# A change to a kernel

A Trainium2 kernel in Tile. Each change is traced through the code before it is run; then its result is given, and at the end why.

## The inputs

From the reference program:

~~~python
D_MODEL = 4096
BATCH = 1
SEQ = 256
DEPTH = 1
CHUNK = 64
GMLP_BLOCK = 128
GMLP_WIDTH = D_MODEL // 2
GMLP_GROUP_DIM = 128
GMLP_GROUPS = GMLP_WIDTH // GMLP_GROUP_DIM
DN_WIDTH = D_MODEL // 2
DN_HEAD_DIM = 128
DN_HEADS = DN_WIDTH // DN_HEAD_DIM
CONV_WIDTH = 4
NORM_EPS = 1e-6
IN_SIZES = (GMLP_WIDTH, GMLP_WIDTH, GMLP_WIDTH, 3 * DN_WIDTH, DN_WIDTH, DN_HEADS, DN_HEADS, D_MODEL, D_MODEL)
N_IN_COLS = 3 * GMLP_WIDTH + 4 * DN_WIDTH + 2 * DN_HEADS + 2 * D_MODEL
kernel_name = "hybrid_gmlp_gated_deltanet_trunk"
_first_inputs = setup_inputs
_narrow_inputs = setup_inputs
~~~

The reference program's inputs, by name, type and shape:

~~~text
x: float32 [1, 256, 4096]
norm_g: float32 [1, 4096]
w_in: float32 [1, 4096, 22560]
conv_w: float32 [1, 4, 6144]
a_log: float32 [1, 16]
dt_bias: float32 [1, 16]
dn_norm_g: float32 [1, 128]
ln_g: float32 [1, 2048]
ln_b: float32 [1, 2048]
w_s: float32 [1, 16, 128, 128]
b_s: float32 [1, 16, 128]
w_br_gmlp: float32 [1, 2048, 4096]
w_br_dn: float32 [1, 2048, 4096]
w_out: float32 [1, 4096, 4096]
final_g: float32 [4096]
~~~

## The kernel

This version passes the check below. Parts that the changes do not touch are left out, as marked.

~~~python
from contextlib import ExitStack
import numpy as np
import concourse.bass as bass
import concourse.tile as tile
from concourse import mybir
from concourse._compat import with_exitstack
F32 = mybir.dt.float32
F32R = mybir.dt.float32r
AF = mybir.ActivationFunctionType
ALU = mybir.AluOpType
AX = mybir.AxisListType
PSUM = bass.MemoryType.PSUM
DRAM = bass.MemoryType.DRAM
P = 128
S = 256
D = 4096
KT = D // P
W = D // 2
NC = 512
EPS = 1e-6
U0, V0, ZG0, Q0, K0, VV0, ZD0, BA0, GG0, GD0 = (
    0, 2048, 4096, 6144, 8192, 10240, 12288, 14336, 14368, 18464)
KPD = 2
LEAD = 3
BLK = 64
# ... lines 26 to 35 stand in the diff
    V, A, T, G = nc.vector, nc.scalar, nc.tensor, nc.gpsimd
    cst = ctx.enter_context(tc.tile_pool(name="cst", bufs=1))
    xtp = ctx.enter_context(tc.tile_pool(name="xtp", bufs=1))
    wp = ctx.enter_context(tc.tile_pool(name="wp", bufs=4))
    dr = ctx.enter_context(tc.tile_pool(name="dr", bufs=1, space=DRAM))
    pm = ctx.enter_context(tc.tile_pool(name="pm", bufs=6, space=PSUM))
    ps = ctx.enter_context(tc.tile_pool(name="ps", bufs=2, space=PSUM))
    def bank():
        return ps.tile([P, 512], F32, name="side")
    ng = cst.tile([P, KT], F32, name="ng")
# ... lines 46 to 48 left out
    wz = wp.tile([P, KPD, NC], F32R, name="wl")[:, 0]
    V.memset(wz.bitcast(F32), 0.0)
    wb = bank()
    for _ in range(WARM):
        T.matmul(wb, lhsT=wz[:, 0:P], rhs=wz, start=True, stop=True)
    xs = [xtp.tile([P, 2, 4, S], F32R, name=f"xs{k}") for k in range(KT // 4)]
# ... lines 55 to 60 left out
    rstd = cst.tile([P, 2], F32, name="rstd")
    dng = cst.tile([P, P], F32, name="dng")
    alog = cst.tile([P, 16], F32, name="alog")
    dtb = cst.tile([P, 16], F32, name="dtb")
# ... lines 65 to 73 left out
    sgs = [dr.tile([P, 2, NC], F32, name=f"sgs{c}") for c in range(16)]
    V.memset(ones, 1.0)
    V.memset(half, -0.5)
    def after(tiles, src):
        for x in tiles:
            G.tensor_copy(x, src[0:x.shape[0]])
    def rs(out, in_, n):
        G.tensor_tensor(out=out, in0=in_, in1=half[:, 0:n], op=ALU.pow)
    lanes = [[], []]
    wait = [0, 0]
    def step():
        for i, q in enumerate(lanes):
            if wait[i] > 0:
                wait[i] -= 1
                continue
            while q:
                try:
                    n = next(q[0])
                    wait[i] = (n or 1) - 1
                    break
                except StopIteration:
                    q.pop(0)
    def drain(only=None):
        while any(q for i, q in enumerate(lanes) if only is None or i in only):
            step()
    def done_by():
        drain()
    def heads(b):
        return b.rearrange("p (h e) -> p h e", h=4)
    def turn(dst, src, tmp):
        V.transpose(out=tmp, in_=src)
# ... lines 105 to 116 left out
    def fetch(job, k, apart=False):
        raw = wp.tile([P, KPD, NC], F32, name="raw", bufs=5)
        src = job.w[k * P:(k + KPD) * P, job.col:job.col + NC].rearrange("(k p) c -> p k c", p=P)
        if apart:
            for kk in range(KPD):
                nc.sync.dma_start(out=raw[:, kk], in_=src[:, kk])
        else:
            nc.sync.dma_start(out=raw, in_=src)
        return raw
    def split0(raw):
        h = wp.tile([P, KPD, NC], F32R, name="wh")
        l = wp.tile([P, KPD, NC], F32R, name="wl")
        r = xraw.pop(0)
        for kk in range(KPD):
            (V.tensor_copy if kk == 0 else A.copy)(h[:, kk], raw[:, kk])
            V.tensor_tensor(out=l[:, kk], in0=raw[:, kk], in1=h[:, kk].bitcast(F32), op=ALU.subtract)
            split_xk(r, kk, kk)
        return h, l
    def split(raw, end=False):
        pool, tag = (pd, "e") if end else (wp, "")
        h = pool.tile([P, KPD, NC], F32R, name="wh" + tag, bufs=TAIL if end else 4)
        l = pool.tile([P, KPD, NC], F32R, name="wl" + tag, bufs=TAIL if end else 4)
        A.copy(h, raw)
        V.tensor_tensor(out=l, in0=raw, in1=h.bitcast(F32), op=ALU.subtract)
        return h, l
    def mms(job, k, h, l, acc, ms=(0, 1)):
        for kk in range(KPD):
            a, r = job.src(k + kk)
            f, e = k + kk == 0, k + kk == job.nk - 1
            for m in ms:
                xh = a[:, 0, r, m * P:(m + 1) * P]
                xl = a[:, 1, r, m * P:(m + 1) * P]
# ... lines 149 to 198 stand in the diff
                nc.scalar.dma_start(out=xraw[i][:, 0], in_=src[:, 0])
                nc.sync.dma_start(out=xraw[i][:, 1], in_=src[:, 1])
            else:
                nc.sync.dma_start(out=xraw[i], in_=src)
    def split_x(i):
        if i < KT // KPD:
            r = xraw.pop(i)
            for kk in range(KPD):
                split_xk(r, kk, i * KPD + kk)
    def split_xk(r, kk, k):
        g = ng[:, k:k + 1]
        h, l = xs[k // 4][:, 0, k % 4], xs[k // 4][:, 1, k % 4]
# ... lines 211 to 229 stand in the diff
                yield
                A.activation(xt, xt, AF.Square, accum_out=st[:, m * 8 + c:m * 8 + c + 1])
        yield
        ss = cst.tile([P, 2], F32, name="ss")
        V.tensor_reduce(out=ss, in_=st.rearrange("p (m c) -> p m c", m=2), axis=AX.X, op=ALU.add)
        V.tensor_scalar(out=ss, in0=ss, scalar1=1.0 / D, scalar2=EPS, op0=ALU.mult, op1=ALU.add)
        rs(rstd, ss, 2)
# ... lines 237 to 254 stand in the diff
        nc.sync.dma_start(out=dtb, in_=t["dt_bias"].partition_broadcast(P))
        yield 2
        nc.sync.dma_start(out=upr, in_=t["upr"])
        nc.sync.dma_start(out=low, in_=t["low"])
        G.memset(zz, 0.0)
        yield 4
        V.tensor_copy(lowr, low)
# ... lines 262 to 271 stand in the diff
                                 scale=rstd[:, m:m + 1], accum_out=vsum[:, m * 4 + c:m * 4 + c + 1])
                yield
                if c == 3:
                    yield from ln_gen()
# ... lines 276 to 281 stand in the diff
        V.tensor_scalar(out=mu, in0=mu, scalar1=1.0 / W, scalar2=None, op0=ALU.mult)
        for m in range(2):
            for c in range(4):
                v = vg[m][:, c * NC:(c + 1) * NC]
                V.tensor_scalar(out=v, in0=v, scalar1=mu[:, m:m + 1], scalar2=None, op0=ALU.subtract)
                j = pb.tile([P, NC], F32, name="xt", bufs=3)
                A.activation(j, v, AF.Square, accum_out=s2[:, m * 4 + c:m * 4 + c + 1])
                yield
        r = pb.tile([P, 2], F32, name="r")
        V.tensor_reduce(out=r, in_=s2.rearrange("p (m c) -> p m c", m=2), axis=AX.X, op=ALU.add)
        V.tensor_scalar(out=r, in0=r, scalar1=1.0 / W, scalar2=EPS, op0=ALU.mult, op1=ALU.add)
        r2 = pb.tile([P, 2], F32, name="r2")
        rs(r2, r, 2)
        yield 2
        for c in range(4):
            for m in range(2):
                v = vg[m][:, c * NC:(c + 1) * NC]
                V.scalar_tensor_tensor(out=v, in0=v, scalar=r2[:, m:m + 1],
                                       in1=lng[:, c * NC:(c + 1) * NC], op0=ALU.mult, op1=ALU.mult)
                V.tensor_tensor(out=v, in0=v, in1=lnb[:, c * NC:(c + 1) * NC], op=ALU.add)
                yield
# ... lines 303 to 308 stand in the diff
                for m in range(2):
                    A.activation(u[:, m], acc[m], AF.Gelu, scale=rstd[:, m:m + 1])
                yield
            lanes[0].append(gen())
        return f
# ... lines 314 to 319 stand in the diff
                yield
                u = gu.pop(c)
                for m in range(2):
                    V.tensor_tensor(out=z[:, m], in0=z[:, m], in1=u[:, m], op=ALU.mult)
                    b = bank()
                    for i in range(4):
                        g = c * 4 + i
                        T.matmul(b[:, i * P:(i + 1) * P], lhsT=wst[:, g], rhs=vg[m][:, g * P:(g + 1) * P],
                                 start=True, stop=True)
                    yield
                    for i in range(4):
                        g = c * 4 + i
                        o = z[:, m, i * P:(i + 1) * P]
                        V.scalar_tensor_tensor(out=o, in0=b[:, i * P:(i + 1) * P], scalar=bs[:, g:g + 1],
                                               in1=o, op0=ALU.add, op1=ALU.mult)
                    yield
                for m in range(2):
                    zm = heads(z[:, m])
                    yield from turn(zm, zm, pb.tile([P, 4, P], F32, name="yt", bufs=2))
                    nc.sync.dma_start(out=ygs[c][:, :, m * P:(m + 1) * P], in_=zm)
# ... lines 340 to 349 stand in the diff
        V.tensor_tensor(out=hl[:, 0:KT, 1], in0=w, in1=hl[:, 0:KT, 0].bitcast(F32), op=ALU.subtract)
        yield 2
        b = bank()
        for k in range(KT):
            T.matmul(b, lhsT=hl[:, k:k + 2].rearrange("p k e c -> p (k e c)"), rhs=xs[k // 4][:, :, k % 4],
# ... lines 355 to 361 stand in the diff
        for m in range(2):
            T.transpose(out=b[:, m * P:m * P + BLK], in_=bt[:, 0, m * P:(m + 1) * P], identity=ident[0:BLK, 0:BLK])
            T.transpose(out=b[:, m * P + BLK:(m + 1) * P], in_=bt[:, 1, m * P:(m + 1) * P],
# ... lines 365 to 395 stand in the diff
            V.tensor_scalar(out=p, in0=p, scalar1=1.0 / n, scalar2=None, op0=ALU.add)
        V.tensor_tensor(out=p, in0=p, in1=q, op=ALU.mult)
        V.scalar_tensor_tensor(out=p, in0=p, scalar=2.0, in1=zp, op0=ALU.mult, op1=ALU.add)
        for m in range(2):
            V.scalar_tensor_tensor(out=gl[:, m], in0=p[:, m], scalar=-1.0, in1=ea, op0=ALU.mult, op1=ALU.mult)
        yield
        V.tensor_copy(glh, gl)
        V.tensor_tensor(out=gll, in0=gl, in1=glh.bitcast(F32), op=ALU.subtract)
        b = bank()
        T.matmul(b[:, 0:16], lhsT=upr, rhs=gl[:, 1], start=True, stop=True)
        T.matmul(b[:, 16:32], lhsT=low, rhs=gl[:, 0], start=True, stop=True)
# ... lines 407 to 422 stand in the diff
        return a.unsqueeze(2).broadcast_to([P, 4, P])
    def done_conv(kind, g):
        c0 = {"q": 0, "k": W, "v": 2 * W}[kind] + g * NC
# ... lines 426 to 440 stand in the diff
                        nc.sync.dma_start(out=h, in_=pre[i:i + S].rearrange("(m p) c -> p m c", m=2))
                    yield 2
                    for m in range(2):
                        if i == 3:
                            V.tensor_tensor(out=x[:, m], in0=x[:, m], in1=cw, op=ALU.mult)
                        else:
                            V.tensor_tensor(out=h[:, m], in0=h[:, m], in1=cw, op=ALU.mult)
                            V.tensor_tensor(out=x[:, m], in0=x[:, m], in1=h[:, m], op=ALU.add)
                yield
                A.activation(x, x, AF.Silu)
                if kind == "v":
                    vtk[g] = x
                    return
                ss = pa.tile([P, 2, 4], F32, name="ss" + kind)
                for m in range(2):
                    sq = tmp2()
                    A.activation(sq, heads(x[:, m]), AF.Square)
                    V.tensor_reduce(out=ss[:, m], in_=sq, axis=AX.X, op=ALU.add)
                yield
                sf = ss.rearrange("p m h -> p (m h)")
                V.tensor_scalar(out=sf, in0=sf, scalar1=EPS, scalar2=None, op0=ALU.add)
                r = pa.tile([P, 2, 4], F32, name="r" + kind)
                rf = r.rearrange("p m h -> p (m h)")
                rs(rf, sf, 8)
# ... lines 465 to 471 stand in the diff
                if kind == "k":
                    ktk[g], kTs[g] = x, xT
                else:
                    qTs[g] = xT
                    lanes[1].append(dn_gen(g))
                yield
            lanes[0].append(gen())
        return f
    def done_zd(g):
        def f(acc):
            z = pa.tile([P, 2, 4, P], F32, name="zg", bufs=2)
            zgs[g] = z
            def gen():
                for m in range(2):
                    A.activation(z[:, m], acc[m].rearrange("p (h e) -> p h e", h=4), AF.Silu,
                                 scale=rstd[:, m:m + 1])
                yield
                V.tensor_tensor(out=z.rearrange("p m h e -> p (m h) e"), in0=z.rearrange("p m h e -> p (m h) e"),
                                in1=dng.unsqueeze(1).broadcast_to([P, 8, P]), op=ALU.mult)
                yield
            lanes[0].append(gen())
        return f
    def dn_gen(g):
        kT, qT, kt, vt = kTs.pop(g), qTs.pop(g), ktk.pop(g), vtk.pop(g)
# ... lines 496 to 499 left out
        for m in range(2):
            gh = pa.tile([P, 4, P], F32R, name="tmp2", bufs=4)
            gw = pa.tile([P, 4, P], F32R, name="tmp2", bufs=4)
# ... lines 503 to 530 left out
            nts.append(nt)
            ats.append(at)
        yield
        for m in range(2):
            for i in range(4):
                nc.sync.dma_start(
# ... lines 537 to 543 stand in the diff
        yield 2
        for c in range(4):
            nc.sync.dma_start(out=nl[c * SUB:(c + 1) * SUB], in_=nscr)
        yield 6
        done = 0.0
        for j in range(SUB - 1):
            n = SUB - 1 - j
            tv = tm[:, :, 0:n]
            V.tensor_tensor(out=tv, in0=xs[:, :, j:j + 1].broadcast_to([P, 8, n]),
                            in1=nl[:, j, j + 1:].unsqueeze(1).broadcast_to([P, 8, n]), op=ALU.mult)
            V.tensor_tensor(out=xs[:, :, j + 1:], in0=xs[:, :, j + 1:], in1=tv, op=ALU.subtract)
            done += 2 * (8 * n / 0.96 + 70)
            if done > (700 if lanes[0] else 1250):
# ... lines 557 to 564 stand in the diff
            nc.sync.dma_start(out=xscr[:, c * 8:(c + 1) * 8], in_=xs[c * SUB:(c + 1) * SUB])
        yield 3
        for m in range(2):
            for i in range(4):
                nc.sync.dma_start(
                    out=xts[m][i * SUB:(i + 1) * SUB, :, i * SUB:(i + 1) * SUB],
# ... lines 571 to 573 left out
        x0 = [tmp2() for _ in range(2)]
# ... lines 575 to 635 left out
        for m in range(2):
            v, xt, nt, at, o = heads(vt[:, m]), xts[m], nts[m], ats[m], os[m]
# ... lines 638 to 672 left out
        s2 = pa.tile([P, 2, 4], F32, name="s2")
# ... lines 674 to 678 left out
        V.tensor_scalar(out=s2, in0=s2, scalar1=1.0 / P, scalar2=EPS, op0=ALU.mult, op1=ALU.add)
        r = pa.tile([P, 2, 4], F32, name="r8")
        rs(r.rearrange("p m h -> p (m h)"), s2.rearrange("p m h -> p (m h)"), 8)
        yield
        zg = zgs.pop(g)
        for m in range(2):
            o = os[m]
            V.tensor_tensor(out=o, in0=o, in1=bc(r[:, m]), op=ALU.mult)
            V.tensor_tensor(out=o, in0=o, in1=zg[:, m], op=ALU.mult)
            yield
# ... lines 689 to 704 stand in the diff
    ys = {}
# ... lines 706 to 713 stand in the diff
                nc.sync.dma_start(out=yr, in_=(ygs + yds)[i])
                ys[i] = pc.tile([P, 2, 4, S], F32R, name=f"ys{i}")
                yield 2
                A.copy(ys[i][:, 0], yr)
                yield
                V.tensor_tensor(out=ys[i][:, 1], in0=yr, in1=ys[i][:, 0].bitcast(F32), op=ALU.subtract)
                yield
        lanes[1].append(gen())
    sig, part = {}, {}
    def before_br(i):
        def f():
            sig[i] = pc.tile([P, 2, NC], F32, name="sg", bufs=4)
            nc.sync.dma_start(out=sig[i], in_=sgs[i])
        return f
    def done_br(i):
        d, second = i // 2, i % 2
        def f(acc):
            s = sig.pop(i)
            def gen():
                for m in range(2):
                    V.tensor_tensor(out=s[:, m], in0=acc[m], in1=s[:, m], op=ALU.mult)
                if not second:
                    part[d] = s
                    yield
                    return
                q = part.pop(d)
                for m in range(2):
                    V.tensor_tensor(out=s[:, m], in0=s[:, m], in1=q[:, m], op=ALU.add)
                yield
                tt = pc.tile([P, 2, 4, P], F32, name="yr", bufs=1)
                for m in range(2):
                    sm, ms = heads(s[:, m]), slice(m * P, (m + 1) * P)
                    yield from turn(sm, sm, tt[:, m])
                    A.copy(xs[d][:, 0, :, ms], sm)
                    V.tensor_tensor(out=xs[d][:, 1, :, ms], in0=sm, in1=xs[d][:, 0, :, ms].bitcast(F32),
                                    op=ALU.subtract)
                    yield
            lanes[0].append(gen())
        return f
    phd = ExitStack()
    pd = None
    fin = {}
    def open_d():
# ... lines 757 to 763 stand in the diff
    xin = {}
    def before_out(c):
        def f():
            if c == 0:
                open_d()
            xin[c] = [pd.tile([P, NC], F32, name="xin", bufs=4) for _ in range(2)]
            for m in range(2):
                nc.sync.dma_start(out=xin[c][m], in_=t["x"][m * P:(m + 1) * P, c * NC:(c + 1) * NC])
            fin[c] = pd.tile([P, NC], F32, name="fg", bufs=2)
            nc.sync.dma_start(out=fin[c], in_=t["final_g"][c * NC:(c + 1) * NC].partition_broadcast(P))
        return f
    def done_out(c):
# ... lines 776 to 782 left out
        def f(acc, only=None):
            if only is not None:
                one(acc, only)
                store(only)
                return
            def gen():
                for m in range(2):
                    one(acc, m)
                yield
                if c == 6:
                    pre = fin["pre"]
                    V.tensor_reduce(out=pre, in_=fin["s"].rearrange("p (m c) -> p m c", m=2)[:, :, 0:7],
                                    axis=AX.X, op=ALU.add)
                    V.tensor_scalar(out=pre, in0=pre, scalar1=1.0 / D, scalar2=EPS, op0=ALU.mult, op1=ALU.add)
            lanes[0].append(gen())
        return f
    def store(m):
        ss = pd.tile([P, 1], F32, name="ssf", bufs=2)
        V.scalar_tensor_tensor(out=ss, in0=fin["s"][:, m * 8 + 7:m * 8 + 8], scalar=1.0 / D,
                               in1=fin["pre"][:, m:m + 1], op0=ALU.mult, op1=ALU.add)
        r = pd.tile([P, 1], F32, name="rf", bufs=2)
        rs(r, ss, 1)
        for i, (a, b) in enumerate(((0, 256), (256, 768), (768, 1280), (1280, 1792), (1792, 2304), (2304, 2816),
# ... lines 806 to 808 left out
                V.tensor_scalar(out=o, in0=o, scalar1=r, scalar2=None, op0=ALU.mult)
            else:
                A.activation(o, o, AF.Copy, scale=r)
            nc.sync.dma_start(out=t["out"][m * P:(m + 1) * P, a:b], in_=o)
    def xsrc(k):
# ... lines 814 to 847 stand in the diff
    "xT": (D, S), "x": (S, D), "norm_g": (P, KT), "w_in": (D, 22560), "conv_w": (4, 3 * W),
    "a_log": (16,), "dt_bias": (16,), "dn_norm_g": (P,), "ln_g": (W,), "ln_b": (W,),
    "w_sT": (P, 16, P), "b_sT": (P, 16), "w_br_gmlp": (W, D), "w_br_dn": (W, D), "w_out": (D, D),
    "final_g": (D,), "ident": (P, P), "upr": (P, P), "low": (P, P), "delta": (P, 8, SUB),
}
def build():
    import concourse.bacc as bacc
    nc = bacc.Bacc("TRN2", target_bir_lowering=False, num_devices=1)
    aps = {n: nc.dram_tensor(n, s, F32, kind="ExternalInput").ap() for n, s in _SHAPES.items()}
    aps["out"] = nc.dram_tensor("out", (S, D), F32, kind="ExternalOutput").ap()
# ... lines 858 to 887 left out
~~~

## The check

Each version is built for the chip and then run in the instruction-level simulator with its race detector on. The run must end, and the outputs must be finite and agree with the reference within bounds. A version can fail by a data race, a semaphore race, a deadlock, NaN or inf, wrong values, a read of memory that it has not written, or a refusal by the build. The simulator fills memory that was never written with NaN and refuses most reads of bytes that still belong to an earlier tile. Tile gives a tile its slot at its first write; tiles of one tag take their slots in the order in which the code first writes them, while other ready work may be reordered; a deadlock over slots is found when the kernel is built.

## Change 1, to the kernel above

~~~diff
--- before.py
+++ after.py
@@ -26,10 +26,19 @@
 SUB = 32
 TAIL = 5
 WARM = 9
+SEVEN = (0, 2, 4, 6, 7, 9, 11, 12, 14)
 class Job:
     def __init__(self, w, col, nk, src, done, before=None):
         self.w, self.col, self.nk, self.src = w, col, nk, src
         self.done, self.before = done, before
+class Block:
+    def __init__(self, w, col, nk, src, forms, done, before=None):
+        self.w, self.col, self.nk, self.src, self.forms = w, col, nk, src, forms
+        self.done, self.before = done, before
+class Piece:
+    def __init__(self, job, k, kind, raws, first=False, last=False, retire=()):
+        self.job, self.k, self.kind, self.raws = job, k, kind, raws
+        self.first, self.last, self.retire = first, last, retire
 @with_exitstack
 def trunk(ctx, tc, t):
     nc = tc.nc
@@ -149,50 +158,161 @@
                 T.matmul(acc[m], lhsT=xh, rhs=h[:, kk], start=f, stop=False)
                 T.matmul(acc[m], lhsT=xh, rhs=l[:, kk], start=False, stop=False)
                 T.matmul(acc[m], lhsT=xl, rhs=h[:, kk], start=False, stop=e)
+    def block_acc():
+        acc = {n: pm.tile([P, 512], F32, name="acc") for n in ("P1", "P6", "P7", "P5", "P4", "P2")}
+        acc["P3"], acc["P8"] = bank(), bank()
+        return acc
+    def plain(job, k, m):
+        a, r = job.src(k)
+        return [a[:, i, r, m * P:(m + 1) * P] for i in range(2)]
+    def quad_mms(p, h, l, acc):
+        job, q = p.job, p.k // 2
+        sm = job.forms.get(q)
+        def form(i):
+            return [sm[:, e, i] for e in range(2)]
+        def x(m, kk):
+            return plain(job, p.k + kk, m)
+        work = {
+            "a": lambda: (("P1", x(0, 0), 0),),
+            "b": lambda: (("P6", form(1), 1), ("P5", form(0), 0)),
+            "d": lambda: (("P7", form(2), 0), ("P4", x(1, 1), 1)),
+            "c": lambda: (("P2", x(0, 1), 1), ("P3", form(3), 0)),
+            "n0": lambda: (("P8", x(1, 0), 0), ("P4", x(1, 0), 1), ("P2", x(0, 0), 1), ("P3", x(0, 0), 0)),
+            "n1": lambda: (("P8", x(1, 1), 0), ("P4", x(1, 1), 1), ("P2", x(0, 1), 1), ("P3", x(0, 1), 0)),
+        }[p.kind]()
+        for name, (xh, xl), i in work:
+            job.left[name] -= 1
+            f, e = name not in job.begun, job.left[name] == 0
+            job.begun.add(name)
+            T.matmul(acc[name], lhsT=xh, rhs=h[:, i], start=f, stop=False)
+            T.matmul(acc[name], lhsT=xh, rhs=l[:, i], start=False, stop=False)
+            T.matmul(acc[name], lhsT=xl, rhs=h[:, i], start=False, stop=e)
+    def block_pieces(job):
+        out = []
+        n = job.nk // 2
+        job.left, job.begun, job.tt = {}, set(), {}
+        for q in range(n):
+            kinds = "abdc" if q in job.forms else ("n0", "n1")
+            for j, kind in enumerate(kinds):
+                out.append(Piece(job, 2 * q, kind, [(job, 2 * q), (job, 2 * q + 1)],
+                                 q == 0 and j == 0, q == n - 1 and j == len(kinds) - 1,
+                                 {"c": [(job, 2 * q), (job, 2 * q + 1)], "n0": [(job, 2 * q)],
+                                  "n1": [(job, 2 * q + 1)]}.get(kind, [])))
+                for name in {"a": ("P1",), "b": ("P6", "P5"), "d": ("P7", "P4"), "c": ("P2", "P3")}.get(
+                        kind, ("P8", "P4", "P2", "P3")):
+                    job.left[name] = job.left.get(name, 0) + 1
+        return out
+    def cut(h, l, src):
+        A.copy(h, src)
+        V.tensor_tensor(out=l, in0=src, in1=h.bitcast(F32), op=ALU.subtract)
+    def quad_split(p, raw):
+        r0, r1 = raw
+        if p.kind == "a":
+            t12 = px.tile([P, 2, NC], F32, name="tt", bufs=3)
+            t34 = px.tile([P, 2, NC], F32, name="tt", bufs=3)
+            V.tensor_tensor(out=t12[:, 0], in0=r0[:, 0], in1=r0[:, 1], op=ALU.add)
+            V.tensor_tensor(out=t12[:, 1], in0=t12[:, 0], in1=r1[:, 0], op=ALU.subtract)
+            h = px.tile([P, 1, NC], F32R, name="s2", bufs=7)
+            l = px.tile([P, 1, NC], F32R, name="s2", bufs=7)
+            cut(h, l, r0[:, 1:2])
+            V.tensor_tensor(out=t34[:, 0], in0=r0[:, 1], in1=t12[:, 1], op=ALU.subtract)
+            V.tensor_tensor(out=t34[:, 1], in0=r1[:, 1], in1=t12[:, 1], op=ALU.subtract)
+            p.job.tt[p.k] = t12, t34
+            return h, l
+        h = wp.tile([P, KPD, NC], F32R, name="wh")
+        l = wp.tile([P, KPD, NC], F32R, name="wl")
+        cut(h, l, {"b": lambda: p.job.tt[p.k][0], "d": lambda: p.job.tt.pop(p.k)[1],
+                   "c": lambda: r1, "n0": lambda: r0, "n1": lambda: r1}[p.kind]())
+        return h, l
     def stream():
-        units = [(j, k) for j in jobs for k in range(0, j.nk, KPD)]
-        raws, sp, acc, late = {}, {}, None, []
-        for i in range(len(units) + LEAD):
-            if i == 0:
-                for n in range(4):
-                    raws[n] = fetch(*units[n], n == 0)
+        pieces = []
+        for j in jobs:
+            if isinstance(j, Block):
+                pieces += block_pieces(j)
+            else:
+                for k in range(0, j.nk, KPD):
+                    pieces.append(Piece(j, k, "std", [(j, k)], k == 0, k + KPD == j.nk, [(j, k)]))
+        order = []
+        for p in pieces:
+            order += [r for r in p.raws if r not in order[-2:]]
+        raws, home, sp, acc, late = {}, {}, {}, None, []
+        room = {"wp": 5, "x": 1}
+        state = dict(got=0, made=0, pairs=0, mm=0)
+        def get(upto):
+            while state["got"] < min(upto, len(order)):
+                n = state["got"]
+                j, k = order[n]
+                quad = isinstance(j, Block)
+                where = "wp" if room["wp"] else "x" if room["x"] and quad else None
+                if where is None:
+                    return
+                if n > 3:
                     first_x(n)
-            elif i + 3 < len(units):
-                first_x(i + 3)
-                raws[i + 3] = fetch(*units[i + 3])
-            if i < len(units):
-                if i == 0:
-                    sp[i] = split0(raws.pop(i))
+                room[where] -= 1
+                home[j, k] = where
+                if not quad:
+                    raws[j, k] = fetch(j, k, n == 0)
                 else:
-                    split_x(i)
-                    sp[i] = split(raws.pop(i), i >= len(units) - TAIL)
-            n = i - LEAD
-            if n >= 0:
-                j, k = units[n]
-                if k == 0:
-                    if j.before:
-                        j.before()
-                    acc = [pm.tile([P, 512], F32, name="acc") for _ in range(2)]
-                u = sp.pop(n)
-                if n < len(units) - TAIL:
-                    mms(j, k, *u, acc)
-                    if k + KPD == j.nk:
-                        j.done(acc)
-                    step()
-                else:
-                    drain()
-                    mms(j, k, *u, acc, (0,))
-                    late.append((k, u))
+                    raw = (wp if where == "wp" else px).tile([P, KPD, NC], F32, name="raw",
+                                                             bufs=5 if where == "wp" else 1)
+                    nc.sync.dma_start(out=raw, in_=j.w[k * P:(k + 1) * P, j.col:j.col + 2 * NC].rearrange(
+                        "p (c n) -> p c n", c=2))
+                    raws[j, k] = raw
+                if n < 4:
+                    first_x(n)
+                state["got"] += 1
+        def make():
+            p = pieces[state["made"]]
+            n = order.index(p.raws[-1])
+            get(n + (4 if p.kind == "std" else 5))
+            if state["made"] == 0:
+                sp[0] = split0(raws[p.raws[0]])
+            elif p.kind == "std":
+                split_x(state["made"])
+                sp[state["made"]] = split(raws[p.raws[0]], state["made"] >= len(pieces) - TAIL)
+            else:
+                sp[state["made"]] = quad_split(p, [raws.get(r) for r in p.raws])
+            for r in p.retire:
+                raws.pop(r)
+                room[home.pop(r)] += 1
+            state["made"] += 1
+            state["pairs"] += p.kind != "a"
+        for c, p in enumerate(pieces):
+            while state["made"] < len(pieces) and (
+                    state["pairs"] < LEAD + 1 or pieces[state["made"]].kind == "a") and state["made"] <= c + 5:
+                make()
+            j = p.job
+            if p.first:
+                if j.before:
+                    j.before()
+                acc = block_acc() if isinstance(j, Block) else [pm.tile([P, 512], F32, name="acc") for _ in range(2)]
+            u = sp.pop(c)
+            if isinstance(j, Block):
+                quad_mms(p, *u, acc)
+                j.done(acc, p)
+            elif c < len(pieces) - TAIL:
+                mms(j, p.k, *u, acc)
+                if p.last:
+                    j.done(acc)
+            else:
+                drain()
+                mms(j, p.k, *u, acc, (0,))
+                late.append((p.k, u))
+            state["pairs"] -= p.kind != "a"
+            state["mm"] += {"a": 3, "b": 6, "c": 6, "d": 6}.get(p.kind, 12)
+            if state["mm"] >= 12:
+                state["mm"] -= 12
+                step()
         j.done(acc, 0)
         for k, u in late:
             mms(j, k, *u, acc, (1,))
         j.done(acc, 1)
-    phb = ExitStack()
-    pb = phb.enter_context(tc.tile_pool(name="pb", bufs=1))
+    phx = ExitStack()
+    px = phx.enter_context(tc.tile_pool(name="px", bufs=1))
     xraw = {}
     def first_x(i):
         if i < KT // KPD:
-            xraw[i] = pb.tile([P, KPD, S], F32, name="xraw", bufs=4)
+            xraw[i] = px.tile([P, KPD, S], F32, name="s2", bufs=7)
             src = t["xT"][i * KPD * P:(i + 1) * KPD * P, :].rearrange("(k p) s -> p k s", p=P)
             if i == 0:
                 nc.scalar.dma_start(out=ng, in_=t["norm_g"])
@@ -211,19 +331,13 @@
         A.activation(h, r[:, kk], AF.Copy, scale=g)
         V.scalar_tensor_tensor(out=l, in0=r[:, kk], scalar=g, in1=h.bitcast(F32),
                                op0=ALU.mult, op1=ALU.subtract)
-    lng = pb.tile([P, W], F32, name="lng")
-    lnb = pb.tile([P, W], F32, name="lnb")
-    wst = pb.tile([P, 16, P], F32, name="wst")
-    bs = pb.tile([P, 16], F32, name="bs")
-    vg = [pb.tile([P, W], F32, name=f"vg{m}") for m in range(2)]
-    vsum = pb.tile([P, 8], F32, name="vsum")
-    st = pb.tile([P, 16], F32, name="st")
+    st = px.tile([P, 16], F32, name="st")
     def norm_gen():
         yield 12
         xend = xs[KT // 4 - 1][:, 1, 3, S - 1:S].bitcast(F32)
         for m in range(2):
             for c in range(8):
-                xt = pb.tile([P, NC], F32, name="xt", bufs=3)
+                xt = px.tile([P, NC], F32, name="s2", bufs=7)
                 if m == 0 and c < 3:
                     after([xt[:, 0:1]], xend)
                 nc.sync.dma_start(out=xt, in_=t["x"][m * P:(m + 1) * P, c * NC:(c + 1) * NC])
@@ -237,18 +351,10 @@
         yield
     def const_gen():
         yield 36
-        zz = pb.tile([3, NC], F32, name="zz")
-        after([lng[:, 0:1], lnb[:, 0:1], wst[:, 0, 0:1], bs[:, 0:1], dng[:, 0:1], alog[:, 0:1], dtb[:, 0:1],
+        zz = px.tile([3, NC], F32, name="zz")
+        after([dng[:, 0:1], alog[:, 0:1], dtb[:, 0:1],
                ident[:, 0:1], upr[:, 0:1], low[:, 0:1], zz[:, 0:1]], rstd[:, 1:2])
         nc.sync.dma_start(out=ident, in_=t["ident"])
-        nc.sync.dma_start(out=lng, in_=t["ln_g"].partition_broadcast(P))
-        yield 2
-        nc.sync.dma_start(out=lnb, in_=t["ln_b"].partition_broadcast(P))
-        yield 2
-        nc.sync.dma_start(out=wst, in_=t["w_sT"])
-        yield 2
-        G.memset(wst[64:P, :, 0:64], 0.0)
-        nc.sync.dma_start(out=bs, in_=t["b_sT"])
         nc.sync.dma_start(out=dng, in_=t["dn_norm_g"].partition_broadcast(P))
         yield 2
         nc.sync.dma_start(out=alog, in_=t["a_log"].partition_broadcast(P))
@@ -262,10 +368,61 @@
         for p in pres.values():
             nc.sync.dma_start(out=p[0:3], in_=zz)
             yield
+    gforms = {q: px.tile([P, 2, 4, P], F32R, name=f"gf{q}") for q in SEVEN}
+    def sums(dst, a):
+        V.tensor_tensor(out=dst[:, 0], in0=a[:, 0, 1], in1=a[:, 1, 1], op=ALU.add)
+        V.tensor_tensor(out=dst[:, 2], in0=a[:, 0, 0], in1=a[:, 0, 1], op=ALU.subtract)
+        V.tensor_tensor(out=dst[:, 1], in0=dst[:, 0], in1=a[:, 0, 0], op=ALU.subtract)
+        V.tensor_tensor(out=dst[:, 3], in0=a[:, 1, 0], in1=dst[:, 1], op=ALU.subtract)
+    def forms_gen():
+        yield 15
+        for q in SEVEN:
+            x = xs[q // 2]
+            k0 = 2 * q % 4
+            a = px.tile([P, 2, 2, P], F32, name="s2", bufs=7)
+            f = px.tile([P, 4, P], F32, name="s2", bufs=7)
+            V.tensor_tensor(out=a.rearrange("p k m s -> p k (m s)"), in0=x[:, 0, k0:k0 + 2].bitcast(F32),
+                            in1=x[:, 1, k0:k0 + 2].bitcast(F32), op=ALU.add)
+            sums(f, a)
+            cut(gforms[q][:, 0], gforms[q][:, 1], f)
+            yield 2 if q % 4 else 1
     lanes[0].append(norm_gen())
     lanes[1].append(const_gen())
+    lanes[1].append(forms_gen())
+    phb, phv = ExitStack(), ExitStack()
+    pb = pv = None
+    late_ = {}
+    def open_v():
+        nonlocal pv
+        pv = phv.enter_context(tc.tile_pool(name="pv", bufs=1, side="right", reuse_waits="tile"))
+        late_["vg"] = [pv.tile([P, W], F32, name=f"vg{m}") for m in range(2)]
+        late_["vsum"] = pv.tile([P, 8], F32, name="vsum")
+    def open_b():
+        nonlocal pb
+        pha.close()
+        pb = phb.enter_context(tc.tile_pool(name="pb", bufs=1, reuse_waits="tile"))
+        lng, lnb = (pb.tile([P, W], F32, name=n) for n in ("lng", "lnb"))
+        wst, bs = pb.tile([P, 16, P], F32, name="wst"), pb.tile([P, 16], F32, name="bs")
+        late_.update(lng=lng, lnb=lnb, wst=wst, bs=bs)
+        nc.sync.dma_start(out=lng, in_=t["ln_g"].partition_broadcast(P))
+        yield 2
+        nc.sync.dma_start(out=lnb, in_=t["ln_b"].partition_broadcast(P))
+        yield 2
+        nc.sync.dma_start(out=wst, in_=t["w_sT"])
+        nc.sync.dma_start(out=bs, in_=t["b_sT"])
+        yield 2
+        G.memset(wst[64:P, :, 0:64], 0.0)
+        late_["open"] = True
+    def need_b():
+        while "open" not in late_:
+            step()
     def done_v(c):
         def f(acc):
+            if c == 0:
+                drain((0,))
+                phq.close()
+                open_v()
+            vg, vsum = late_["vg"], late_["vsum"]
             def gen():
                 for m in range(2):
                     A.activation(vg[m][:, c * NC:(c + 1) * NC], acc[m], AF.Gelu,
@@ -276,6 +433,9 @@
             lanes[0].append(gen())
         return f
     def ln_gen():
+        while "open" not in late_:
+            yield
+        vg, vsum, lng, lnb = (late_[n] for n in ("vg", "vsum", "lng", "lnb"))
         mu = pb.tile([P, 2], F32, name="mu")
         s2 = pb.tile([P, 8], F32, name="s2")
         V.tensor_reduce(out=mu, in_=vsum.rearrange("p (m c) -> p m c", m=2), axis=AX.X, op=ALU.add)
@@ -303,6 +463,7 @@
     gu = {}
     def done_u(c):
         def f(acc):
+            need_b()
             u = pb.tile([P, 2, NC], F32, name="gu", bufs=2)
             gu[c] = u
             def gen():
@@ -314,6 +475,7 @@
     def done_z(c):
         def f(acc):
             z = pb.tile([P, 2, NC], F32, name="zt", bufs=2)
+            vg, wst, bs = late_["vg"], late_["wst"], late_["bs"]
             def gen():
                 for m in range(2):
                     A.activation(z[:, m], acc[m], AF.Silu, scale=rstd[:, m:m + 1])
@@ -340,10 +502,10 @@
             lanes[0].append(gen())
         return f
     def ba_gen():
-        w = pb.tile([P, KT, 32], F32, name="gu", bufs=2)
+        w = pq.tile([P, KT, 32], F32, name="tok4", bufs=3)
         nc.sync.dma_start(out=w, in_=t["w_in"][:, BA0:BA0 + 32].rearrange("(k p) c -> p k c", p=P))
         yield 6
-        hl = pb.tile([P, KT + 1, 2, 32], F32R, name="bahl")
+        hl = pa.tile([P, KT + 1, 2, 32], F32R, name="big")
         V.memset(hl[:, KT].bitcast(F32), 0.0)
         A.copy(hl[:, 0:KT, 0], w)
         yield
@@ -355,7 +517,7 @@
                      start=k == 0, stop=k == KT - 1)
             if k % 4 == 3:
                 yield
-        bt = pb.tile([BLK, 2, S], F32, name="bt")
+        bt = pa.tile([BLK, 2, S], F32, name="tmp2", bufs=4)
         A.copy(bt, b[0:BLK].rearrange("p (e s) -> p e s", e=2))
         yield 2
         b = bank()
@@ -365,31 +527,31 @@
                         identity=ident[0:BLK, 0:BLK])
         yield
         bv = b[:, 0:S].rearrange("p (m c) -> p m c", m=2)
-        ba = pb.tile([P, 2, 32], F32, name="ba")
+        ba = pa.tile([P, 2, 32], F32, name="ba")
         A.copy(ba, bv[:, :, 32:64])
         V.tensor_tensor(out=ba, in0=ba, in1=bv[:, :, 64:96], op=ALU.add)
         V.tensor_tensor(out=ba, in0=ba, in1=bv[:, :, 0:32], op=ALU.add)
-        z = pb.tile([P, 2, 16], F32, name="z")
+        z = pa.tile([P, 2, 16], F32, name="z")
         for m in range(2):
             A.activation(beta[:, m], ba[:, m, 0:16], AF.Sigmoid, scale=rstd[:, m:m + 1])
             V.scalar_tensor_tensor(out=z[:, m], in0=ba[:, m, 16:32], scalar=rstd[:, m:m + 1],
                                    in1=dtb, op0=ALU.mult, op1=ALU.add)
         yield
-        zp = pb.tile([P, 2, 16], F32, name="zp")
+        zp = pa.tile([P, 2, 16], F32, name="zp")
         V.tensor_scalar(out=zp, in0=z, scalar1=0.0, scalar2=None, op0=ALU.max)
-        u = pb.tile([P, 2, 16], F32, name="u")
+        u = pa.tile([P, 2, 16], F32, name="u")
         V.scalar_tensor_tensor(out=u, in0=zp, scalar=-2.0, in1=z, op0=ALU.mult, op1=ALU.add)
         A.activation(u, u, AF.Exp)
-        ea = pb.tile([P, 16], F32, name="ea")
+        ea = pa.tile([P, 16], F32, name="ea")
         A.activation(ea, alog, AF.Exp)
         yield
-        q = pb.tile([P, 2, 16], F32, name="q")
+        q = pa.tile([P, 2, 16], F32, name="q")
         V.tensor_scalar(out=q, in0=u, scalar1=2.0, scalar2=None, op0=ALU.add)
         V.reciprocal(q, q)
         V.tensor_tensor(out=q, in0=q, in1=u, op=ALU.mult)
-        q2 = pb.tile([P, 2, 16], F32, name="q2")
+        q2 = pa.tile([P, 2, 16], F32, name="q2")
         V.tensor_tensor(out=q2, in0=q, in1=q, op=ALU.mult)
-        p = pb.tile([P, 2, 16], F32, name="p")
+        p = pa.tile([P, 2, 16], F32, name="p")
         V.tensor_scalar(out=p, in0=q2, scalar1=1.0 / 19, scalar2=1.0 / 17, op0=ALU.mult, op1=ALU.add)
         for n in (15, 13, 11, 9, 7, 5, 3, 1):
             V.tensor_tensor(out=p, in0=p, in1=q2, op=ALU.mult)
@@ -407,16 +569,19 @@
         A.activation(gam, b[:, 0:16], AF.Exp)
         A.activation(kdec, b[:, 16:32], AF.Exp)
         yield
-    pha = ExitStack()
-    pa = None
+    pha, phq = ExitStack(), ExitStack()
+    pa = pq = None
     def open_a():
-        nonlocal pa
+        nonlocal pa, pq
         done_by()
-        phb.close()
-        pa = pha.enter_context(tc.tile_pool(name="pa", bufs=1))
+        phx.close()
+        pa = pha.enter_context(tc.tile_pool(name="pa", bufs=1, reuse_waits="tile"))
+        pq = phq.enter_context(tc.tile_pool(name="pq", bufs=1, side="right", reuse_waits="tile"))
+        lanes[1].append(ba_gen())
+    dn_done = [0]
     kTs, qTs, ktk, vtk, zgs = {}, {}, {}, {}, {}
     def tok4():
-        return pa.tile([P, 2, NC], F32, name="tok4", bufs=4)
+        return pq.tile([P, 2, NC], F32, name="tok4", bufs=3)
     def tmp2():
         return pa.tile([P, 4, P], F32, name="tmp2", bufs=4)
     def bc(a):
@@ -426,15 +591,17 @@
         pre = pres[kind, g]
         def f(acc):
             def gen():
+                while dn_done[0] < g - 1:
+                    yield
                 x = (tok4() if kind == "q" else
-                     pa.tile([P, 2, NC], F32, name=kind + "tok", bufs=2 if kind == "v" else 1))
+                     pa.tile([P, 2, NC], F32, name=kind + "tok", bufs=2))
                 for m in range(2):
                     A.activation(x[:, m], acc[m], AF.Copy, scale=rstd[:, m:m + 1])
                 yield
                 nc.sync.dma_start(out=pre[3:].rearrange("(m p) c -> p m c", m=2), in_=x)
                 yield
                 for i in (3, 0, 1, 2):
-                    cw = pa.tile([P, NC], F32, name="cw", bufs=2)
+                    cw = pq.tile([P, NC], F32, name="cw", bufs=2)
                     nc.sync.dma_start(out=cw, in_=t["conv_w"][i, c0:c0 + NC].partition_broadcast(P))
                     if i < 3:
                         h = tok4()
@@ -465,7 +632,7 @@
                 if kind == "q":
                     G.tensor_scalar(out=rf, in0=rf, scalar1=float(P) ** -0.5, scalar2=None, op0=ALU.mult)
                 yield 2
-                xT = pa.tile([P, 4, S], F32, name=kind + "T")
+                xT = pa.tile([P, 4, S], F32, name=kind + "T", bufs=2)
                 for m in range(2):
                     V.tensor_tensor(out=heads(x[:, m]), in0=heads(x[:, m]), in1=bc(r[:, m]), op=ALU.mult)
                     yield from turn(xT[:, :, m * P:(m + 1) * P], heads(x[:, m]), tmp2())
@@ -537,7 +704,7 @@
                     out=nscr.rearrange("(m i h) a b -> m i a h b", m=2, i=4)[m, i],
                     in_=nts[m][i * SUB:(i + 1) * SUB, :, i * SUB:(i + 1) * SUB])
             yield
-        nl = pa.tile([P, SUB, SUB], F32, name="nl")
+        nl = pa.tile([P, SUB, SUB], F32, name="big")
         xs = pa.tile([P, 8, SUB], F32, name="xs")
         tm = pa.tile([P, 8, SUB], F32, name="tm")
         nc.sync.dma_start(out=xs, in_=t["delta"])
@@ -557,8 +724,8 @@
                 done = 0.0
                 yield
         xscr = dr.tile([32, SUB, SUB], F32, name="xscr", bufs=2)
-        big = pa.tile([P, 6, 4, P], F32, name="big")
-        xts, os, w, st_ = [big[:, 0], big[:, 1]], [big[:, 2], big[:, 3]], big[:, 4], big[:, 5]
+        big = pa.tile([P, 4, 4, P], F32, name="big")
+        xts, os, w, st_ = [big[:, 0], big[:, 1]], [heads(vt[:, m]) for m in range(2)], big[:, 2], big[:, 3]
         G.memset(big[:, 0:2], 0.0)
         yield 2
         for c in range(4):
@@ -689,16 +856,50 @@
         for m in range(2):
             yield from turn(os[m], os[m], tmp2())
             nc.sync.dma_start(out=yds[g][:, :, m * P:(m + 1) * P], in_=os[m])
+        dn_done[0] = g + 1
+        if g == 3:
+            yield from open_b()
     def done_gate(i):
         def f(acc):
             z = (pc.tile([P, 2, NC], F32, name="sg", bufs=4) if pc else
-                 tok4())
+                 pb.tile([P, 2, NC], F32, name="gu", bufs=2) if pb else px.tile([P, 2, NC], F32, name="sg", bufs=3))
             def gen():
                 for m in range(2):
                     A.activation(z[:, m], acc[m], AF.Sigmoid, scale=rstd[:, m:m + 1])
                 yield
                 nc.sync.dma_start(out=sgs[i], in_=z)
             lanes[0].append(gen())
+        return f
+    def sums_out(acc, p, z):
+        job = p.job
+        z0, z1 = z
+        for need, do in (
+                ("P1", lambda: A.copy(z1[:, 0], acc["P1"])),
+                ("P6", lambda: V.tensor_tensor(out=z0[:, 0], in0=acc["P6"], in1=z1[:, 0], op=ALU.add)),
+                ("P7", lambda: V.tensor_tensor(out=z1[:, 1], in0=z0[:, 0], in1=acc["P7"], op=ALU.subtract)),
+                ("P5", lambda: V.tensor_tensor(out=z0[:, 0], in0=acc["P5"], in1=z0[:, 0], op=ALU.subtract)),
+                ("P5", lambda: V.tensor_tensor(out=z0[:, 1], in0=acc["P5"], in1=z1[:, 1], op=ALU.subtract)),
+                ("P4", lambda: V.tensor_tensor(out=z1[:, 1], in0=acc["P4"], in1=z1[:, 1], op=ALU.add)),
+                ("P2", lambda: V.tensor_tensor(out=z1[:, 0], in0=acc["P2"], in1=z1[:, 0], op=ALU.add)),
+                ("P3", lambda: V.tensor_tensor(out=z0[:, 0], in0=acc["P3"], in1=z0[:, 0], op=ALU.add)),
+                ("P8", lambda: V.tensor_tensor(out=z0[:, 1], in0=acc["P8"], in1=z0[:, 1], op=ALU.add))):
+            while job.left[need]:
+                yield
+            do()
+    def done_gates(i0):
+        def f(acc, p):
+            job = p.job
+            if p.first:
+                job.z = [px.tile([P, 2, NC], F32, name="sg", bufs=3) for _ in range(2)]
+                job.out = sums_out(acc, p, job.z)
+            if next(job.out, "end") == "end":
+                def gen():
+                    for c in range(2):
+                        for m in range(2):
+                            A.activation(job.z[c][:, m], job.z[c][:, m], AF.Sigmoid, scale=rstd[:, m:m + 1])
+                        yield
+                        nc.sync.dma_start(out=sgs[i0 + 2 * c], in_=job.z[c])
+                lanes[0].append(gen())
         return f
     phc = ExitStack()
     pc = None
@@ -706,8 +907,9 @@
     def open_c():
         nonlocal pc
         done_by()
-        pha.close()
-        pc = phc.enter_context(tc.tile_pool(name="pc", bufs=1))
+        phv.close()
+        phb.close()
+        pc = phc.enter_context(tc.tile_pool(name="pc", bufs=1, reuse_waits="tile"))
         def gen():
             for i in range(8):
                 yr = pc.tile([P, 4, S], F32, name="yr", bufs=1)
@@ -757,7 +959,7 @@
         nonlocal pd
         done_by()
         phc.close()
-        pd = phd.enter_context(tc.tile_pool(name="pd", bufs=1))
+        pd = phd.enter_context(tc.tile_pool(name="pd", bufs=1, reuse_waits="tile"))
         fin["o"] = [pd.tile([P, D], F32, name=f"fo{m}") for m in range(2)]
         fin["s"] = pd.tile([P, 16], F32, name="fs")
         fin["pre"] = pd.tile([P, 2], F32, name="pre")
@@ -814,34 +1016,33 @@
         return xs[k // 4], k % 4
     win = t["w_in"]
     jobs = []
+    gcol = (GG0, GD0)
+    for i in (0, 2):
+        jobs.append(Job(win, GG0 + i // 2 * NC, KT, xsrc, done_gate(i)))
+    for i in (1, 4, 5, 8, 9, 12):
+        jobs.append(Block(win, gcol[i % 2] + i // 2 * NC, KT, xsrc, gforms, done_gates(i)))
+    for g in range(4):
+        jobs.append(Job(win, VV0 + g * NC, KT, xsrc, done_conv("v", g)))
+        jobs.append(Job(win, K0 + g * NC, KT, xsrc, done_conv("k", g)))
+        jobs.append(Job(win, Q0 + g * NC, KT, xsrc, done_conv("q", g)))
+        jobs.append(Job(win, ZD0 + g * NC, KT, xsrc, done_zd(g)))
+    def first_a(acc, f=jobs[8].done):
+        open_a()
+        f(acc)
+    jobs[8].done = first_a
     for c in range(4):
         jobs.append(Job(win, V0 + c * NC, KT, xsrc, done_v(c)))
     for c in range(4):
         jobs.append(Job(win, U0 + c * NC, KT, xsrc, done_u(c)))
         jobs.append(Job(win, ZG0 + c * NC, KT, xsrc, done_z(c)))
-    for g in range(4):
-        jobs.append(Job(win, VV0 + g * NC, KT, xsrc, done_conv("v", g)))
-        jobs.append(Job(win, K0 + g * NC, KT, xsrc, done_conv("k", g)))
-        jobs.append(Job(win, Q0 + g * NC, KT, xsrc, done_conv("q", g)))
-        jobs.append(Job(win, ZD0 + g * NC, KT, xsrc, done_zd(g)))
-        for i in range(g * 3, 16 if g == 3 else g * 3 + 3):
-            d, second = i // 2, i % 2
-            jobs.append(Job(win, (GD0 if second else GG0) + d * NC, KT, xsrc, done_gate(i),
-                            open_c if i == 14 else None))
+    for i in (13, 15):
+        jobs.append(Job(win, GD0 + i // 2 * NC, KT, xsrc, done_gate(i), open_c if i == 15 else None))
     for i in range(16):
         d, second = i // 2, i % 2
         jobs.append(Job(t["w_br_dn"] if second else t["w_br_gmlp"], d * NC, KT // 2,
                         (lambda k, s=second * 4: (ys[s + k // 4], k % 4)), done_br(i), before_br(i)))
     for c in range(8):
         jobs.append(Job(t["w_out"], c * NC, KT, xsrc, done_out(c), before_out(c)))
-    def start_ba(acc, f=jobs[10].done):
-        f(acc)
-        lanes[1].append(ba_gen())
-    jobs[10].done = start_ba
-    def first_a(acc, f=jobs[12].done):
-        open_a()
-        f(acc)
-    jobs[12].done = first_a
     stream()
     phd.close()
 _SHAPES = {
~~~

### Trace

1. Hunks, in order.
 - SEVEN (nine values of q), Block and Piece are added.
 - `stream` now works on pieces. A block takes six `acc` banks of `pm` and both `side` banks of `ps`. Raw tiles come from `wp` (5) and `px` (1).
 - `px` replaces the early `pb`. Its tag `s2` (7 bufs) serves xraw, xt, form temporaries and split halves.
 - Loading of lng, lnb, wst and bs moves from `const_gen` to `open_b`.
 - `gforms` (nine [P,2,4,P] tiles), `forms_gen`, `open_v` and `open_b` are added.
 - `ba_gen` moves to `pa`/`pq`, and its hl takes tag `big`.
 - `open_a` opens `pa` on the left and `pq` on the right. `tok4` drops to 3 bufs; ktok, kT and qT take 2.
 - `done_conv` waits on `dn_done`. `os` now lies in `vt`, and nl shares tag `big`.
 - `sums_out` and `done_gates` are added. `open_c` closes `phv` and `phb`.
 - Job order: gates 0 and 2 as plain jobs, six blocks, sixteen delta-net jobs, V, U/Z, gates 13 and 15, branches, out.

2. Space in the first phase. xs takes 8 × 8192 = 65536 B. `wp` takes 5 × 4096 + 8 × 4096 = 53248 B. `px` takes s2 14336, tt 12288, raw 4096, sg 12288, gforms 9 × 4096 = 36864, zz 2048 and st 64, or 81984 B. The sum is 200768 B. The Trainium skill's SBUF page gives about 208 KiB usable, leaving about 12000 B for `cst`. Part of `cst` is left out, so the total cannot be formed; the printed tiles (ng 128, dng 512, small ones) do not fill it.

3. PSUM when the first block opens. Are the six `acc` slots free at piece 32? Each std piece adds 12 to `state["mm"]`, so piece c makes step call c+1. In lane 0, `norm_gen` runs `yield 12` at call 1 and resumes at call 13. There is one xt per call, so the sixteenth is at call 28. The last Square is at call 29, rstd comes from the code that follows it, and the generator is exhausted about call 31. Gate 0 is then read out, and gate 2's `acc` after piece 31, near call 32. The plain gates are evacuated about when block 1 starts. Closed.

4. Tag `s2` around that point. At c = 28 `make` reaches piece 31, then piece 32 of kind "a", whose h and l take two `s2` slots. The last xt was written at call 28, which is c = 27. No xt stands behind block tiles in the tag order. Closed.

5. Side banks. P3 and P8 hold both `side` slots through each block. Does any lane ask for `bank()` meanwhile? `ba_gen` is appended only in `open_a`, run by job 8's done, and the gate and const generators use none. Closed.

6. Counts in a block. With q = 0 the kinds are a, b, d, c; with q = 1 they are n0, n1; q = 15 is not in SEVEN, so the last piece is n1. P1, P6, P7 and P5 end at q = 14, and P2, P3, P4 and P8 end at q = 15. `f` is set once through `job.begun` and `e` when `left` reaches 0. In `sums_out`, z1[:,0] is written from P1 before P6 reads it, and z0[:,0] before P7 and P5. The final n1 finds every count at 0, so `next(job.out, "end")` returns "end" and the DMA generator is queued. Bookkeeping holds.

7. Who writes `gforms`, and when? The only writer is `cut(gforms[q][:, 0], gforms[q][:, 1], f)` in `forms_gen`. The appends are `lanes[1].append(const_gen())` and then `lanes[1].append(forms_gen())`. `step` advances only the head: `n = next(q[0])`, followed by `break`. The next generator is reached only after StopIteration pops the head.

8. Lane 1 by number. At call 1 `const_gen` runs `yield 36`, so `wait[1]` = 35. Calls 2 to 36 only decrement it. Call 37 resumes it: ident, dng, `yield 2`, alog, further printed waits including `yield 2` and `yield 4`, then one yield per entry of `pres`. `forms_gen` therefore cannot start before about call 47, and then begins with `yield 15`. Its first `cut`, for q = 0, comes no earlier than about call 60.

9. First read. Pieces 0 to 31 are the two std gates. Piece 32 is block 1, q = 0, kind "a", and takes x(0, 0) from xs. Piece 33, kind "b", runs `("P6", form(1), 1)` with `form(i)` = `[sm[:, e, i] for e in range(2)]` and `sm = job.forms.get(0)`. This is the `T.matmul` with lhsT = gforms[0][:, 0, 1]. At that point 32 step calls have been made and lane 1 still counts down its 36.

10. Could anything run the lane sooner? `drain()` stands in the tail, in `open_a` (job 8), in `open_c` and in `open_d`; `need_b` comes with job U. None comes before piece 33. `make` and `get` do not call `step`. Could the scheduler place the later write ahead? Dependencies follow the order in which the code issues accesses: the matmul is traced first, so the later `cut` is a write after a read and must follow it. The suspicion stands: the operand has no earlier writer. The whole q = 0 group (b, d, c) reads it, and q = 2, 4 and further ones of block 1 follow within a few dozen calls, also early.

11. Other places, briefly. `big` in `pa` is used in turn by hl, nl and big, in one lane, in program order. `os` over `vt` depends on lines 575 to 672, which are left out. The `dn_done` wait in lane 0 holds an `acc` while lane 1 goes on under `step`; how far it holds depends on left-out yields. All of these come after `open_a`, long after piece 33.

12. Weighing. The printed lines fix the order of `gforms` on every schedule: read at piece 33, first written some 27 or more steps later. A tile with no write has no contents, and the simulator would show NaN there. The forecast is a failure reported as a read of never-written memory, before NaN can travel to an output.

Verdict before the run: it reads memory that it has not written, or goes out of bounds (chance of passing: 4 in 100).

### Result

The version read memory that it had not written, or went out of bounds.

~~~text
RuntimeError: Attempt to read data for sbuf tensor gf0_154 (id: 34) accessed memory that's uninitialized
~~~

## Trying a fix

Steps 7 to 9 found this fault: gf0 in the message is gforms[0], read by piece 33 while forms_gen waits behind const_gen. The repair must put all nine writes before that read; exchanging the appends does so and keeps both generators and the blocks.

~~~diff
--- before.py
+++ after.py
@@ -388,6 +388,6 @@
             yield 2 if q % 4 else 1
     lanes[0].append(norm_gen())
+    lanes[1].append(forms_gen())
     lanes[1].append(const_gen())
-    lanes[1].append(forms_gen())
     phb, phv = ExitStack(), ExitStack()
     pb = pv = None
~~~

With forms_gen at the head, call 16 writes q = 0 and call 29 writes q = 14, before piece 33; every xs slice is split by c = 12. Form temporaries now share the seven s2 slots with xt and the first block halves, but each pair is finished within its step. const_gen resumes near call 67, well before open_a drains it. No space is added. The larger risk is a fault in the delta-net phase, whose left-out lines now use vt for os. Chance of passing: 72 in 100.

The patched version read memory that it had not written, or went out of bounds.

~~~text
RuntimeError: Attempt to read data for sbuf tensor ys7_16795 (id: 2929) accessed memory that's potentially conflicting with
  - vg0_11953 (line 398, id: 2175)
~~~

### A second try, on top of the first

The first fault is gone; gf0 no longer shows, and another fault appears that it hid. ys7 is read while its bytes still belong to vg0 of pv. In open_c, gen spends four step calls a tile: A.copy of ys[i] falls at call 4i + 3, the subtraction at 4i + 4, so 31 and 32 for ys[7]. Change 1 moved open_c to gate 15. From there come 16 gate pieces, 8 of branch 0 and 6 of branch 1 before k = 12, which reads ys[7] after 30 calls; the tile has no writer yet. ys[6], read after 28 calls, is written at 27 and 28. Two gates used to follow open_c. Opening it before gate 13 restores 16 calls; vg is finished there, since done_by drains the last done_z, so no yield needs cutting.

~~~diff
--- before.py
+++ after.py
@@ -1037,5 +1037,5 @@
         jobs.append(Job(win, ZG0 + c * NC, KT, xsrc, done_z(c)))
     for i in (13, 15):
-        jobs.append(Job(win, GD0 + i // 2 * NC, KT, xsrc, done_gate(i), open_c if i == 15 else None))
+        jobs.append(Job(win, GD0 + i // 2 * NC, KT, xsrc, done_gate(i), open_c if i == 13 else None))
     for i in range(16):
         d, second = i // 2, i % 2
~~~

The first read of ys[7] now comes after 46 step calls, against writes at 31 and 32, and ys[0] to ys[6] gain the same 16. pc holds the same tiles beside xs, wp and cst, so the space total does not grow; both gates take sg slots of pc, two of four, as before change 1. done_by finishes the last U/Z work before pv and pb close. Wrong values from os over vt, or a race, could still show. Chance of passing: 82 in 100.

The patched version passed the check.

The run confirms both moves together: `forms_gen` first, and `open_c` before gate 13. The patch cures both faults by order alone; it was not run on a chip. It gives up the interleaving, in the order of the code, of the last `done_z` work with gate 13, which `done_by` now drains first. The `pb` arm of `done_gate` has no user left and could go. Nothing but call counts holds either order: the last form is written at call 29 and the first is read after 32 calls, and ys[7] is finished at call 32 and read after 46. The first try asked for more than the rule does: each of the nine forms needs its write only before its own first read, and only q = 0 must be written before piece 33. The order that was run puts all nine before it.

## Why change 1 failed

The deciding rule in both faults, a tile that a matmul multiplies must be written in program order before the matmul reads it, rests on the messages and on the order in the code. A dependency orders only accesses already issued; it cannot supply a writer that a lane issues later.

Before the change the matmuls that `stream` issued for the `w_in` jobs read only `xs` and the split weights, and no lane fills those before the branches, so the gates needed no such order. The branch matmuls did read lane-filled tiles. They were protected only by distance: two gates, 32 calls, stood between `open_c` and branch 0. The change left one gate there. In one case the bytes had no earlier owner, so the read found them uninitialized; in the other they had lain in a closed pool, so the read found an earlier tile.

By the code a chip would be harmed both times. The form products of block 1, the early ones of block 2 and the last products of branch 1 would use whatever bytes lay there, and a later write cannot mend sums already issued. Not run on a chip.

The trace in hindsight. The forecast was right for the first fault. Steps 7 to 9 decided it: lane order, call count, first reader at piece 33. Step 8 gave only lower bounds, "about call 47" and "about call 60"; with twelve `pres` entries, likely from the (kind, g) pairs used, they are 57 and 72, which widens the gap. Step 2 left the `cst` total open because lines are left out; the message came from a run, so the build had found the space.

The trace named no second fault, and one was there. Step 1 listed the new job order, and step 10 named `open_c` only as a place that drains. The list in step 10 leaves out `drain((0,))` in `done_v`, which also comes long after piece 33, so its conclusion holds. Counting calls from it to the first read of each `ys` tile would have shown the shortfall. Step 11 left `os` over `vt` and the `dn_done` wait open on left-out lines; the patched version keeps both and passes the simulator.

To carry over. When a change makes matmuls read tiles that a queued generator fills, or moves the jobs around such a reader, count the step calls before each first read against every yield of that generator and of those ahead of it in the same lane, and look for a wait that forces the fill.
